# A change to a kernel

A Trainium2 kernel in raw Bass. Each change is traced through the code before it is run; then its result is given, and at the end why.

## The inputs

From the reference program:

~~~python
D_MODEL = 1024
BATCH = 1
SEQ = 512
DEPTH = 1
D_MIX = D_MODEL
HEAD_DIM = 64
ATTN_WIDTH = D_MIX // 2
CONV_WIDTH = D_MIX - ATTN_WIDTH
N_HEADS = ATTN_WIDTH // HEAD_DIM
N_KV_HEADS = 2
GQA_GROUP = N_HEADS // N_KV_HEADS
KV_WIDTH = N_KV_HEADS * HEAD_DIM
N_CONV_GROUPS = CONV_WIDTH // HEAD_DIM
WINDOW = 128
CONV_K = 3
IN_WIDTH = ATTN_WIDTH + 2 * KV_WIDTH + 3 * CONV_WIDTH
N_KEYS = 128
N_EXPERTS = N_KEYS * N_KEYS
PEER_HEADS = 8
PEER_TOPK = 16
D_KEY = 256
D_HALF = D_KEY // 2
PEER_CHUNK = 128
EPS = 1e-6
NEG = -1e30
GRID_W = 64
F32 = jnp.float32
HY_WIDTH = D_MODEL // 4
NA_HEAD_DIM = 64
NA_WIDTH = D_MODEL // 2
NA_HEADS = NA_WIDTH // NA_HEAD_DIM
POOL_WIDTH = D_MODEL // 4
POOL_WINDOWS = (2, 4, 8, 16)
POOL_GROUPS = len(POOL_WINDOWS)
POOL_GROUP_DIM = POOL_WIDTH // POOL_GROUPS
IN_WIDTH_2 = 3 * HY_WIDTH + 3 * NA_WIDTH + POOL_WIDTH
SHORT_CONV = 3
FILTER_EMB = 33
FILTER_BANDS = (FILTER_EMB - 1) // 2
FILTER_HIDDEN = 64
DECAY_FAST = 0.3
DECAY_SLOW = 1.5
def setup_inputs(seed=0):
    out = dict(first_inputs(seed))
    for name, value in second_inputs(seed + 1).items():
        if name != "x":
            out[name + "_2"] = value
    return out
def setup_inputs(seed=0):
    import zlib
    import numpy as np
    out = dict(_drawn_inputs(seed))
    spreads = {}
    factors = {'attn_sinks': 64.0,
     'attn_out_g': 3.065,
     'conv_out_g': 3.553,
     'norm2_g': 2.739,
     'norm1_g_2': 2.71,
     'hy_short_b_2': 2.717,
     'hy_f_b1_2': 3.338,
     'hy_f_b2_2': 3.04,
     'hy_f_freq_2': 5.482,
     'na_rpb_2': 7.916,
     'mix_norm_g_2': 3.263,
     'norm2_g_2': 4.824,
     'final_g_2': 8.749}
    for name, (base, spread) in spreads.items():
        noise = np.random.default_rng([zlib.crc32(name.encode()), seed]).standard_normal(out[name].shape)
        drawn = base * np.exp(spread * noise) if base else spread * noise
        out[name] = __import__('jax').numpy.asarray(drawn.astype(out[name].dtype))
    for name, factor in factors.items():
        out[name] = (out[name] * factor).astype(out[name].dtype)
    return out
~~~

## The kernel

This version passes the check below. Parts that the changes do not touch are left out, as marked.

~~~python
from contextlib import ExitStack
import concourse.bass as bass
import numpy as np
from concourse import mybir
F32 = mybir.dt.float32
U32 = mybir.dt.uint32
F32R = mybir.dt.float32r
ALU = mybir.AluOpType
ACT = mybir.ActivationFunctionType
AX = mybir.AxisListType
P = 128
T = 512
# ... lines 13 to 17 left out
BANK = 512
# ... lines 19 to 26 left out
DENSE = T - P
SPAN = 64
SPANS = DENSE // SPAN
# ... lines 30 to 56 left out
def split_hi(eng, part, src):
    return eng.copy(part, src)
# ... lines 59 to 168 left out
def product_phase(nc, name, chunks, width, extra_loads=()):
    RAW, SPLIT, PARTS = 6, 6, 4
    TILES = KD // PARTS
    pieces = [(n, h) for n in range(len(chunks)) for h in range(PARTS)]
    last_of = [PARTS * n + PARTS for n in range(len(chunks))]
    with Scope(nc, name) as s:
# ... lines 175 to 186 left out
        with nc.Block() as block:
# ... lines 188 to 198 left out
            def _(pe):
                for p, (n, h) in enumerate(pieces):
# ... lines 201 to 206 left out
                    for o, (m, cols, operands, _, _) in enumerate(chunks[n][1]):
                        for k in range(TILES):
                            for i, (w_part, part) in enumerate(((0, 0), (0, 1), (1, 0))):
                                a, b = operands(w[:, w_part, k], part, h * TILES + k)
                                last = nc.tensor.matmul(
                                    banks[0:m, 4 * (n % 2) + o, 0:cols], a, b,
                                    start=(h == 0 and k == 0 and i == 0),
                                    stop=(h == PARTS - 1 and k == TILES - 1 and i == 2))
                    last.then_inc(piece_done, 1)
            def run(eng, nc_eng, on_act, taken, step, split_piece):
# ... lines 217 to 223 left out
                for p, (n, h) in enumerate(pieces):
                    split_piece(p)
                    if h == PARTS - 1 and n >= 1:
# ... lines 227 to 310 left out
def first_projection(nc, A, h_t, feat, values):
# ... lines 312 to 315 left out
    with Scope(nc, "in1b") as s:
        bias = s.sb("bias", [P, 18])
        v_bias = s.sb("v_bias", [P, P])
        def feature(col, f):
            return (P, T, lambda w_k, part, k: (w_k[:, col:col + P], h_t[:, part, k, :]), f % 2 == 0,
                    add_column_to(feat[:, f, :], bias[:, f:f + 1]))
        def query(f):
            return (P, T, lambda w_k, part, k: (w_k[:, P * f:P * f + P], h_t[:, part, k, :]), False,
                    add_and_scale_to(feat[:, f, :], bias[:, f:f + 1], DH ** -0.5))
        def token(t):
            return (P, P, lambda w_k, part, k: (h_t[:, part, k, t * P:(t + 1) * P], w_k[:, 256:384]), t % 2 == 0,
# ... lines 327 to 352 left out
def out_projection(nc, name, w_dram, mix_t, x, bias_dram=None, gate=None):
    w = weight_tiles(w_dram)
    with Scope(nc, name + "b") as s:
        b_rows = s.sb("b_rows", [P, D])
        part = s.sb("part", [P, 2, BANK])
        def output(n, t):
            cols = slice(n * BANK, (n + 1) * BANK)
            def take(eng, bank, step):
                src = bank
                if gate is not None:
                    src = part[:, t % 2, :]
# ... lines 364 to 370 left out
def query_projection(nc, A, h_t, query_t):
    w = weight_tiles(A["w_query"])
    def feature(col, f):
        return (P, T, lambda w_k, part, k: (w_k[:, col:col + P], h_t[:, part, k, :]), f % 2 == 0,
# ... lines 375 to 462 left out
def peer_value_phase(nc, A, dots_dram, weight_dram, x, gate, expert, slot_coef, gathered, values):
    DT = DENSE // P
    with Scope(nc, "val") as s:
        v_raw, dot, weight, coef, part = values.raw, values.dot, values.weight, values.coef, values.part
# ... lines 467 to 479 left out
        with nc.Block() as block:
# ... lines 481 to 503 left out
            def _(dve):
# ... lines 505 to 513 left out
                def coefficients(turn):
# ... lines 515 to 519 left out
                    for a in range(2):
                        nc.vector.tensor_tensor(
                            coef[:, b, a].rearrange("p (s t) -> p s t", s=SPANS),
                            dot[:, b, a].rearrange("p (s t) -> p s t", s=SPANS),
# ... lines 524 to 540 left out
                for o in range(8):
# ... lines 542 to 545 left out
                    step(nc.vector.tensor_tensor(part[:, o % 2, :], banks[:, o, :], gate[:, cols], ALU.mult))
                    nc.vector.tensor_tensor(x[:, t, cols], part[:, o % 2, :], x[:, t, cols], ALU.add)
# ... lines 548 to 570 left out
HY, NA, PW = 256, 512, 256
# ... lines 572 to 579 left out
def second_projection(nc, A, h_t, qk, values):
    w = weight_tiles(A["w_in_2"][0])
    Q = 3 * HY
    def feature(col, f):
        return (P, T, lambda w_k, part, k: (w_k[:, col:col + P], h_t[:, part, k, :]), f % 2 == 0,
                scale_to(qk[:, f, :], DH ** -0.5) if f < 4 else copy_to(qk[:, f, :]))
    def token(t):
        return (P, NA, lambda w_k, part, k: (h_t[:, part, k, t * P:(t + 1) * P], w_k[:, :]), t % 2 == 0,
# ... lines 588 to 593 left out
class ExpertPieces:
    FIRST, MORE, EARLY = 14, 3, 6
# ... lines 596 to 617 left out
def moe_phase(nc, A, ident, x, h_row, h_dram, rows_stored, logit_t, rstd, pieces, out):
    KF = FF // P
    UNITS = pieces.UNITS
    with Scope(nc, "moe") as s:
# ... lines 622 to 672 left out
        with nc.Block() as block:
# ... lines 674 to 837 left out
            def _(dve):
# ... lines 839 to 870 left out
                def add_part(i, o):
                    part = x[:, o // 2, (o % 2) * BANK:(o % 2 + 1) * BANK]
                    dve.wait_ge(spread_done, i * 8 + o + 1)
                    nc.vector.tensor_tensor(part, y_ps[:, o % 2, :], part, ALU.add).then_inc(added, 1)
# ... lines 875 to 893 left out
                        build_spread(i - 1)
                        for o in range(8):
                            add_part(i - 1, o)
                    hidden(i)
                build_spread(NPAIR - 1)
                dve.wait_ge(g_loaded, 16)
                for t in range(NT):
                    add_part(NPAIR - 1, 2 * t)
                    add_part(NPAIR - 1, 2 * t + 1)
                    if t >= 1:
                        mean_of(t - 1)
                        row_of(t - 1)
                mean_of(NT - 1)
                row_of(NT - 1)
class Order:
    def __init__(self, eng, sem):
        self.eng, self.sem, self.n = eng, sem, 0
    def add(self, ins):
        ins.then_inc(self.sem, 1)
        self.n += 1
        return self.n
    def after(self, number):
        if number:
            self.eng.wait_ge(self.sem, number)
class SparseTokens:
    NR = 4
    def __init__(self, nc, s, rows_dram, expert, name, gathered):
        self.nc, self.rows_dram, self.expert, self.gathered = nc, rows_dram, expert, gathered
        self.rows = s.sb(f"{name}_rows", [P, self.NR, D])
        self.used = s.sem(f"{name}_used")
    def gather(self, pool, c):
        b = c % self.NR
        if c >= self.NR:
            pool.wait_ge(self.used, c - self.NR + 1)
        self.nc.gpsimd.indirect_dma_start(
            out=self.rows[:, b, :], out_offset=None, in_=self.rows_dram,
            in_offset=bass.IndirectOffsetOnAxis(ap=self.expert[:, c:c + 1], axis=0)).then_inc(self.gathered[b], 16)
    def wait(self, eng, c):
        eng.wait_ge(self.gathered[c % self.NR], 16 * (c // self.NR + 1))
def peer_first_phase(nc, A, ident, dots, shared, score, choice, h_row, expert, slot_coef, weight_dram, gathered, values):
    FIRST, LAG, SET = 56, 4, 8
    SETS = DENSE // SET
    LOOP = 6
    LOOPS = (FIRST - 2) // LOOP
    PER_SPAN = SPAN // SET
    PARTS = 8
    PART = NKEY // PARTS
    at = NT * NC * NKEY
    with Scope(nc, "peer") as s:
        cand = shared[:, at:at + PH * PK * PK].rearrange("p (h i j) -> p h i j", h=PH, i=PK)
        at += PH * PK * PK
        hot = shared[:, at:at + PH * PK * PK].rearrange("p (s i) -> p s i", i=PK)
        at += PH * PK * PK
        shifted = shared[:, at:at + NT * PH * PK].rearrange("p (t h k) -> p t h k", t=NT, h=PH)
        at += NT * PH * PK
        expd = shared[:, at:at + NT * PH * PK].rearrange("p (n k) -> p n k", k=PK)
        stage = shared[:].rearrange("p (b e t) -> p b e t", b=2, e=NKEY)
        val = s.sb("val", [P, NC, PK])
        idx = s.sb("idx", [P, NC, PK], U32)
        idx_f = s.sb("idx_f", [P, NC, PK])
        best = s.sb("best", [P, PH, PK])
        place = s.sb("place", [P, PH, PK], U32)
        place_part = s.sb("place_part", [P, PH, PK], U32)
        place_f = s.sb("place_f", [P, PH, PK])
        total = s.sb("total", [P, NT * PH])
        total_inv = s.sb("total_inv", [P, NT * PH])
        iota = s.sb("iota", [P, NKEY])
        choice_t = s.sb("choice_t", [P, 3, DENSE])
        hot1 = s.sb("hot1", [P, 2, SET, NKEY])
        hot2 = s.sb("hot2", [P, 2, SET, NKEY])
        expert_f = s.sb("expert_f", [P, P])
        slot_dot = s.sb("slot_dot", [P, P])
        slot_gelu = s.sb("slot_gelu", [P, P])
        sparse = SparseTokens(nc, s, A["peer_u"], expert, "u", gathered)
        banks = s.ps("banks", [P, 4, BANK])
        h_ps = s.ps("h_ps", [P, 2, BANK])
        (iota_loaded, order, shift_ready, exp_ready, expert_ready, choice_ready, turned, choice_turned, hot1_ready,
         hot2_ready, gated, product_done, staged, h_ready, slot_gelu_ready) = (s.sem(x) for x in (
             "iota_loaded", "order", "shift_ready", "exp_ready", "expert_ready", "choice_ready", "turned",
             "choice_turned", "hot1_ready", "hot2_ready", "gated", "product_done", "staged", "h_ready",
# ... lines 974 to 980 stand in the diff
            return range(min(P, P * r // (LEFT - 5)), min(P, P * (r + 1) // (LEFT - 5)))
        with nc.Block() as block:
            @block.sync
            def _(sp):
                sp.dma_start(iota[:], rows(A["iota"], P)).then_inc(iota_loaded, 16)
                sp.wait_ge(h_ready, 1)
                with sp.Fori(0, LOOPS) as i:
                    for j in range(LOOP):
                        dots.load(sp, i * LOOP + j, i, j)
                for j in range(FIRST - LOOPS * LOOP):
                    dots.load(sp, LOOPS * LOOP + j, LOOPS, j)
                def store_part(span, part):
                    if part == 0:
                        sp.wait_ge(staged, PER_SPAN * (span + 1))
                    sp.dma_start(weight_dram[span, :, part * PART:(part + 1) * PART, :],
                                 stage[:, span % 2, part * PART:(part + 1) * PART, :]).then_inc(stored[span % 2], 16)
# ... lines 997 to 1003 stand in the diff
                for turn in range(2):
                    values.load_rows(sp, turn)
                    values.load_dots(sp, turn, dots.dots_dram)
                while part < PARTS * SPANS:
                    store_part(part // PARTS, part % PARTS)
                    part += 1
                for b in range(2):
                    sp.wait_ge(stored[b], 16 * PARTS * (SPANS // 2))
                values.load_weights(sp, 0, weight_dram)
                for b in range(2):
                    sp.wait_ge(dots.stored[b], 16 + 16 * ETILES // 2)
            @block.gpsimd
            def _(pool):
                dots.credits(pool, "gpsimd")
                with pool.Fori(0, LOOPS) as i:
                    for j in range(LOOP):
                        dots.split_pool(pool, i * LOOP + j, i, j)
                for r in range(LOOPS * LOOP - FIRST, LEFT):
                    dots.split_pool(pool, FIRST + r, (FIRST + r) // LOOP, (FIRST + r) % LOOP)
                    if r == -1:
                        pool.wait_ge(expert_ready, 1)
                        for c in range(sparse.NR):
                            sparse.gather(pool, c)
                    for c in slots_of(r):
                        if c >= sparse.NR:
                            sparse.gather(pool, c)
            @block.tensor
            def _(pe):
                dots.credits(pe, "tensor")
                with pe.Fori(0, LOOPS) as i:
                    for j in range(LOOP):
                        dots.dot(pe, i * LOOP + j, i, j)
                for r in range(LOOPS * LOOP - FIRST, LEFT):
                    dots.dot(pe, FIRST + r, (FIRST + r) // LOOP, (FIRST + r) % LOOP)
                    if r == 1:
                        pe.wait_ge(choice_ready, 1)
                        for i in range(3):
                            for t in range(1, NT):
                                last = nc.tensor.transpose(banks[:, i, (t - 1) * P:t * P], choice[:, i, t, :], ident[:])
                            last.then_inc(turned, 1)
                    n = set_of(r)
                    if n is not None:
                        pe.wait_ge(hot2_ready, n + 1)
                        pe.wait_ge(gated, n + 1)
                        if n >= 2:
                            pe.wait_ge(staged, n - 1)
                        for q in range(SET):
                            last = nc.tensor.matmul(banks[:, 2 * (n % 2) + q // 4, (q % 4) * NKEY:(q % 4 + 1) * NKEY],
                                                    hot2[:, n % 2, q, :], hot1[:, n % 2, q, :], start=True, stop=True)
                        last.then_inc(product_done, 1)
            @block.scalar
            def _(act):
                dots.credits(act, "scalar")
                nc.scalar.preload_act_table(ACT.Gelu)
                dots.split_scalar(act, 0, 0, 0)
                dots.split_scalar(act, 1, 0, 1)
                with act.Fori(0, LOOPS) as i:
                    for j in range(LOOP):
                        dots.split_scalar(act, i * LOOP + (j + 2), i, j + 2)
                        dots.activate(act, i * LOOP + j, i, j)
                def gate_set(n):
                    act.wait_ge(hot1_ready, n + 1)
                    for q in range(SET):
                        last = nc.scalar.activation(hot1[:, n % 2, q, :], hot1[:, n % 2, q, :], ACT.Copy,
                                                    scale=choice_t[:, 2, n * SET + q:n * SET + q + 1])
                    last.then_inc(gated, 1)
                def stage_set(n):
                    span, to = n // PER_SPAN, (n % PER_SPAN) * SET
                    act.wait_ge(product_done, n + 1)
                    if span >= 2 and to == 0:
                        act.wait_ge(stored[span % 2], 16 * PARTS * (span // 2))
                    nc.scalar.copy(
                        stage[:, span % 2, :, to:to + SET],
                        banks[:, 2 * (n % 2):2 * (n % 2) + 2, :].rearrange("p b (t e) -> p e (b t)", e=NKEY)
                    ).then_inc(staged, 1)
                for r in range(LOOPS * LOOP - FIRST, LEFT):
                    if r + 2 < LEFT:
                        dots.split_scalar(act, FIRST + r + 2, (FIRST + r + 2) // LOOP, (FIRST + r + 2) % LOOP)
                    dots.activate(act, FIRST + r, (FIRST + r) // LOOP, (FIRST + r) % LOOP)
                    if r == -1:
# ... lines 1084 to 1093 left out
            def _(dve):
# ... lines 1095 to 1161 left out
                for r in range(LEFT):
# ... lines 1163 to 1266 left out
def opening_phase(nc, A, ident, x, ada, to_t, ones, loads, ada_dram, spec_dram):
# ... lines 1268 to 1270 left out
    with Scope(nc, "open") as s:
# ... lines 1272 to 1314 left out
        with nc.Block() as block:
# ... lines 1316 to 1411 left out
            def _(dve):
# ... lines 1413 to 1415 left out
                def sine_argument(i):
# ... lines 1417 to 1421 left out
                    for part in (PI_1, PI_2, PI_3):
                        step(nc.vector.scalar_tensor_tensor(out=arg[:], in0=turns[:], scalar=-part, in1=arg[:],
# ... lines 1424 to 1459 left out
def first_mixer(nc, A, ident, feat, values, attn, conv_y, ada, gate2, ada_dram):
    PIECES, SLOTS = 2 * KD, 4
    w = weight_tiles(A["w_ada"])
    with Scope(nc, "att1") as s:
        mask = s.sb("mask", [P, 2 * P])
        sinks = s.sb("sinks", [P, NH])
        def part(h):
            return slice(64 * (h % 2), 64 * (h % 2) + 64)
        att = Attention(
            nc, s, ident, [(n, h) for n in range(NT) for h in range(NH)],
            q_of=lambda n, h: feat[part(h), h // 2, n * P:(n + 1) * P],
            k_of=lambda n, h: feat[part(h), 4 + h // 4, max(n - 1, 0) * P:(n + 1) * P],
# ... lines 1472 to 1578 left out
def second_mixer(nc, A, ident, h_t, qk, values, attn, hy_y, pool_y, spec_dram):
# ... lines 1580 to 1589 left out
    with Scope(nc, "mix2") as s:
# ... lines 1591 to 1614 left out
        part = s.sb("part", [P, 2, HY])
# ... lines 1616 to 1644 left out
        with nc.Block() as block:
# ... lines 1646 to 1772 left out
            def _(dve):
# ... lines 1774 to 1790 left out
                def spectrum(hf):
# ... lines 1792 to 1799 left out
                    for out, a, b, op in ((out_cos, ec, es, ALU.subtract), (out_sin, es, ec, ALU.add)):
                        out_seq(nc.vector.tensor_tensor(out[:, sl], zc, a, ALU.mult))
                        out_seq(nc.vector.tensor_tensor(part[:], zs, b, ALU.mult))
                        nc.vector.tensor_tensor(out[:, sl], out[:, sl], part[:], op).then_inc(out_ready, 1)
# ... lines 1804 to 1928 left out
class ValueRows:
    def __init__(self, nc, s, A, shared):
# ... lines 1931 to 1939 left out
        self.weight = room(8 * DENSE).rearrange("p (b s a t) -> p b s a t", b=2, s=SPANS, a=4)
        self.part = room(2 * BANK).rearrange("p (o n) -> p o n", o=2)
# ... lines 1942 to 1953 left out
def program(nc, A, out, taps=None):
# ... lines 1955 to 1968 left out
    weight_dram = nc.dram_tensor("expert_weights", (SPANS, NKEY, NKEY, SPAN), F32, kind="Internal").ap()
# ... lines 1970 to 2130 left out
~~~

## The check

Each version is built for the chip and then run in the instruction-level simulator with its race detector on. The run must end, and the outputs must be finite and agree with the reference within bounds. A version can fail by a data race, a semaphore race, a deadlock, NaN or inf, wrong values, a read of memory that it has not written, or a refusal by the build. The simulator fills memory that was never written with NaN and refuses most reads of bytes that still belong to an earlier tile.

## Change 1, to the kernel above

~~~diff
--- before.py
+++ after.py
@@ -974,7 +974,11 @@
              "slot_gelu_ready"))
         stored = [s.sem(f"stored{b}") for b in range(2)]
         LEFT = ETILES - FIRST
-        after_tile = [LAG + 4 * n // 3 for n in range(SETS)]
+        after_tile = [LAG + (LEFT - 12) * n // SETS for n in range(SETS)]
+        LAST_SPAN = PARTS * (SPANS - 1)
+        def store_from(part):
+            staged_at = after_tile[PER_SPAN * (part // PARTS + 1) - 1]
+            return staged_at + 4 + part % PARTS if part < LAST_SPAN else staged_at + 4 + part % PARTS // 2
         def set_of(r):
             return after_tile.index(r) if r in after_tile else None
         def slots_of(r):
@@ -997,7 +1001,7 @@
                 part = 0
                 for r in range(LEFT):
                     dots.load(sp, FIRST + r, (FIRST + r) // LOOP, (FIRST + r) % LOOP)
-                    while part < PARTS * SPANS and r >= after_tile[PER_SPAN * (part // PARTS + 1) - 1] + 4 + part % PARTS:
+                    while part < PARTS * SPANS and r >= store_from(part):
                         store_part(part // PARTS, part % PARTS)
                         part += 1
                 sp.wait_ge(stored[0], 16 * PARTS * (SPANS // 2))
~~~

### Trace

1. The hunks, in order.
 - Hunk 1a: `after_tile` changes slope. It feeds `set_of`, so it moves the tiles at which PE multiplies a set into `banks`.
 - Hunk 1b: adds the plain integer `LAST_SPAN` and the function `store_from`.
 - Hunk 2: the guard of SP's `store_part` becomes `r >= store_from(part)`. It touches `stage`, `weight_dram`, `staged` and `stored[0..1]`.

2. Sizes. DENSE = 512 - 128 = 384, SPANS = 6, SETS = 384/8 = 48 and PER_SPAN = 8. With 16384 experts in tiles of 128, ETILES is 128 (its definition is left out), so LEFT = 72. The old value 4 + 4·47//3 = 66 fits this.

3. `after_tile`: is every set still reached exactly once? By precedence it is 4 + (60·n)//48.
 - n = 0..8 gives 4, 5, 6, 7, 9, 10, 11, 12, 14; n = 24 gives 34; n = 47 gives 62.
 - The step 60/48 is above 1, so no value repeats and `index` finds every n. All are below 72, so PE issues 48 products.
 - The first tile stays 4, after the transposes at `r == 1`.

4. PE pacing: can the denser schedule overwrite a bank or lock up? Runs of adjacent tiles grow from three sets to four.
 - Bank pair 2·(n%2) is reused two sets later, guarded by `pe.wait_ge(staged, n - 1)`, which means set n-2 has been copied out. The operands are guarded by `hot2_ready` and `gated`, n+1 each.
 - Two sets apart were already as close as two tiles (4 and 6), and the new minimum is also two. Only n-2 is waited for, so a fourth adjacent set adds no tighter demand.
 - The calls of `gate_set` and `stage_set`, and DVE's building of the sets, lie in left-out lines; the printed waits go by set number, not tile.

5. `store_from` by span. The last sets of the spans are n = 7, 15, 23, 31, 39, 47, at tiles 12, 22, 32, 42, 52, 62.
 - Span 0 stores at r = 16..23, span 1 at 26..33, span 2 at 36..43, span 3 at 46..53, span 4 at 56..63.
 - Span 5 has parts 40..47. Python groups `part % PARTS // 2` left to right, giving 0,0,1,1,2,2,3,3, so r = 66, 66, 67, 67, 68, 68, 69, 69.
 - The sequence never decreases. At part 48, `part < PARTS * SPANS` short-circuits before `after_tile[55]` could be indexed.

6. Can SP block for ever on `staged`? Part 0 waits for 8·(span+1), in order ahead of later `dots.load` calls. The distance from a span's last product tile to that wait is 4 tiles, as in the old guard: old 13→17 and 66→70, new 12→16 and 62→66. In the old schedule, r = 70 already demanded all 48 stagings before the load of r = 71, so the final copy could not depend on the loop's last load. The new demand at 66 follows product tile 62 by the same distance.

7. Can ACT block on `stored`? The first copies of spans 2, 3, 4, 5 are n = 16, 24, 32, 40, at product tiles 24, 34, 44, 54. Each waits for the span two earlier, whose last part is issued at 23, 33, 43, 53. The store is one SP iteration earlier each time. The old margin was also one (24 against 25, 35 against 36). Each SP trip issues its load before its store, and the stores waited for come in earlier trips than the product tiles of those copies, so a cycle through `stored` looks unlikely.

8. Does any store race with a copy into `stage`? ACT's wait is 128·(span//2). For span 3 it is `stored[1]` ≥ 128, all eight parts of span 1. Span 3's own stores cannot contribute, because SP first needs `staged` ≥ 32. Two stores per trip in span 5 share `stored[1]`, but only the total 384 is awaited afterwards. Separate parts cover disjoint 16-row slices.

9. Tail after the loop. `sp.wait_ge(stored[0], 384)` needs spans 0, 2, 4, finished being issued by r = 63. Previously parts 42..47 remained for the later `while part < PARTS * SPANS`; now it runs zero times, with all 48 stores issued already. The final waits on both `stored` semaphores still total 384 each, before `values.load_weights` reads `weight_dram`. `load_rows` and `load_dots` keep their preceding wait.

10. Weighing. Arithmetic and data are unchanged; only placement moves. The riskiest new access is the paired store of span 5 inside the load loop, closed by `sp.wait_ge(staged, PER_SPAN * (span + 1))` at its part 0. The remaining doubt is a deadlock through the left-out ACT and DVE pacing, though the margins that matter are kept. The forecast is a pass.

Verdict before the run: it passes the check (chance of passing: 88 in 100).

### Result

The version passed the check. It also gave the right result on a Trainium2 chip.

## Why change 1 passed

A near version deadlocked:

~~~text
DeadlockException: Deadlock detected!
simulate(): machine quiescent with 11 timeline(s) still parked — deadlock:
  Core 0: ACT waits for SP, SP waits for ACT.
  The program has branches, so an instruction said to be still to come may never run.
  Core 0: ACT is stuck at I-8333 (EventSemaphore, just before kernel.py:58): dots_u_loaded0 (Sem249) is 656 and must be >= 672. SP I-3772 (DMACopy, kernel.py:436) would add 16, but comes 2 instructions after I-3769, where SP is stuck; 1 more instruction would add to it.
[cut]
~~~

From that version to this one:

~~~diff
--- before.py
+++ after.py
@@ -975,9 +975,9 @@
         stored = [s.sem(f"stored{b}") for b in range(2)]
         LEFT = ETILES - FIRST
-        after_tile = [LAG + (LEFT - 10) * n // SETS for n in range(SETS)]
+        after_tile = [LAG + (LEFT - 12) * n // SETS for n in range(SETS)]
         LAST_SPAN = PARTS * (SPANS - 1)
         def store_from(part):
             staged_at = after_tile[PER_SPAN * (part // PARTS + 1) - 1]
-            return staged_at + 4 + part % PARTS if part < LAST_SPAN else staged_at + 2 + part % PARTS // 2
+            return staged_at + 4 + part % PARTS if part < LAST_SPAN else staged_at + 4 + part % PARTS // 2
         def set_of(r):
             return after_tile.index(r) if r in after_tile else None
~~~

The place most likely to break is the cycle between SP and ACT. On trip r, SP loads tile FIRST + r before `store_part`, and part 0 then waits on `staged`. ACT begins trip r with `dots.split_scalar(act, FIRST + r + 2, ...)`, which needs a load two tiles ahead. If SP stops at tile s + d, where s is the tile of the span's last product, ACT can get through trip s + d - 2 at most. The final copy must come by then.

The line that keeps it right is `staged_at + 4 + part % PARTS // 2`. Set 47 is multiplied at tile 62 and SP stops at 66, so ACT can reach trip 64, two trips after the product.

The near version has its last product at 4 + 62·47//48 = 64 and `staged_at + 2`, so SP also stops at 66. ACT stalls at the start of trip 65, which needs r = 67. The message fits: `dots_u_loaded0` is 656 and needs 672, the 42nd load, which is tile 56 + 67 = 123 if there are three slots (likely). The load sits behind SP's stuck wait. The copy's exact trip is left out, but the deadlock implies it comes after trip 64 there. The rule comes from the code and the message.

The trace in hindsight. The forecast was right. Step 6 decided it: the distance from last product to store wait stays 4, 13→17 and 66→70 before, 12→16 and 62→66 after. Recounting confirms the product tiles, the store trips, the margins of 24 against 25 and 35 against 36, and the totals of 384. Step 6 leaned on the old schedule and did not name the printed cause of the limit, ACT's look-ahead of two tiles. Steps 4 and 7 rested partly on the left-out calls of `gate_set` and `stage_set`, and step 2 on ETILES being 128. The pass, in the simulator and on the chip, settles step 10's doubt about deadlock through that pacing for this version.

To carry over. When a blocking store is moved within a load loop, count the tiles from the producing step to the store's wait and subtract the consumer's load look-ahead; the copy that signals the wait must fit in what remains.
